# A change to a kernel

A Trainium2 kernel in raw Bass. Each change is traced through the code before it is run; then its result is given, and at the end why.

## The inputs

From the reference program:

~~~python
D_MODEL = 1024
BATCH = 1
SEQ = 512
DEPTH = 1
DEC_BATCH = 8
DEC_SEQ = 4
PAST_LEN = 256
PAGE_SIZE = 128
HEAD_DIM = 64
H_A = 6
H_B = 6
C_GROUPS = 4
C_GROUP_DIM = 64
W_A = H_A * HEAD_DIM
W_B = H_B * HEAD_DIM
W_C = C_GROUPS * C_GROUP_DIM
MIX_WIDTH = W_A + W_B + W_C
IN_WIDTH = 3 * W_A + 3 * W_B + 2 * W_C
MOBA_BLOCK = 256
MOBA_TOPK = 3
MOBA_QBLOCK = 64
SB_QBLOCK = 128
CHUNK = 128
D_FF = 4 * D_MODEL
DEEPNORM_ALPHA = (2 * DEPTH) ** 0.25
DEEPNORM_BETA = (8 * DEPTH) ** -0.25
LN_EPS = 1e-5
kernel_name = 'hymba_moba_stickbreak_gmlp_deepnorm_step'
_drawn_inputs = setup_inputs
def setup_inputs(seed: int = 0) -> dict:
    key = jax.random.key(seed)
    ks = jax.random.split(key, 24)
    n_pages = PAST_LEN // PAGE_SIZE
    n_used = DEC_BATCH * n_pages
    n_pool = n_used + n_used // 4
    f32 = jnp.float32
    nrm = lambda k, shape, s: jax.random.normal(k, shape, f32) * s
    cshape = (DEPTH, n_pool, PAGE_SIZE, H_A, HEAD_DIM)
    cshape_b = (DEPTH, n_pool, PAGE_SIZE, H_B, HEAD_DIM)
    page_table = jax.random.permutation(ks[6], n_pool)[:n_used].astype(jnp.int32).reshape(DEC_BATCH, n_pages)
    w_in = nrm(ks[7], (DEPTH, D_MODEL, IN_WIDTH), D_MODEL ** -0.5)
    col = jnp.arange(IN_WIDTH)
    is_value = ((col >= 2 * W_A) & (col < 3 * W_A)) | ((col >= 3 * W_A + 2 * W_B) & (col < 3 * W_A + 3 * W_B))
    w_in = w_in * jnp.where(is_value, DEEPNORM_BETA, 1.0).astype(f32)
    return {
        'x_prompt': nrm(ks[0], (BATCH, SEQ, D_MODEL), 1.0),
        'x_sample': nrm(ks[1], (DEC_BATCH, DEC_SEQ, D_MODEL), 1.0),
        'cache_k_a': nrm(ks[2], cshape, 1.0),
        'cache_v_a': nrm(ks[3], cshape, 1.0),
        'cache_k_b': nrm(ks[4], cshape_b, 1.0),
        'cache_v_b': nrm(ks[5], cshape_b, 1.0),
        'page_table': page_table,
        'ln_in_g': 1.0 + nrm(ks[8], (D_MODEL,), 0.02),
        'ln_in_b': nrm(ks[9], (D_MODEL,), 0.02),
        'w_in': w_in,
        'w_out': nrm(ks[10], (DEPTH, MIX_WIDTH, D_MODEL), MIX_WIDTH ** -0.5 * DEEPNORM_BETA),
        'w_spatial': nrm(ks[11], (DEPTH, C_GROUPS, CHUNK, CHUNK), CHUNK ** -0.5),
        'b_spatial': 1.0 + nrm(ks[12], (DEPTH, C_GROUPS, CHUNK), 0.1),
        'ln_c_g': 1.0 + nrm(ks[13], (DEPTH, C_GROUPS, C_GROUP_DIM), 0.02),
        'ln_c_b': nrm(ks[14], (DEPTH, C_GROUPS, C_GROUP_DIM), 0.02),
        'ln1_g': 1.0 + nrm(ks[15], (DEPTH, D_MODEL), 0.02),
        'ln1_b': nrm(ks[16], (DEPTH, D_MODEL), 0.02),
        'w_ff1': nrm(ks[17], (DEPTH, D_MODEL, D_FF), D_MODEL ** -0.5 * DEEPNORM_BETA),
        'w_ff2': nrm(ks[18], (DEPTH, D_FF, D_MODEL), D_FF ** -0.5 * DEEPNORM_BETA),
        'ln2_g': 1.0 + nrm(ks[19], (DEPTH, D_MODEL), 0.02),
        'ln2_b': nrm(ks[20], (DEPTH, D_MODEL), 0.02),
    }
def setup_inputs(seed=0):
    import zlib
    import numpy as np
    out = dict(_drawn_inputs(seed))
    spreads = {}
    factors = {'b_spatial': 2.86,
     'ln_c_b': 2.917,
     'ln1_g': 7.824,
     'ln1_b': 7.8,
     'ln2_g': 8.055,
     'ln2_b': 8.361}
    for name, (base, spread) in spreads.items():
        noise = np.random.default_rng([zlib.crc32(name.encode()), seed]).standard_normal(out[name].shape)
        drawn = base * np.exp(spread * noise) if base else spread * noise
        out[name] = __import__('jax').numpy.asarray(drawn.astype(out[name].dtype))
    for name, factor in factors.items():
        out[name] = (out[name] * factor).astype(out[name].dtype)
    return out
~~~

## The kernel

This version passes the check below. Parts that the changes do not touch are left out, as marked.

~~~python
from contextlib import ExitStack
import numpy as np
from concourse import mybir
ALU = mybir.AluOpType
ACT = mybir.ActivationFunctionType
AX_X = mybir.AxisListType.X
F32 = mybir.dt.float32
F32R = mybir.dt.float32r
I32 = mybir.dt.int32
P = 128
D_MODEL = 1024
KT = D_MODEL // P
# ... lines 13 to 15 left out
NS = NB * NQ
T = SEQ + NS
QT = SEQ // P
CUT = NS + 2 * P
WIDE = (T - CUT, CUT)
SAMPLES, PROMPT = slice(0, NS), slice(NS, T)
HD = 64
H = 6
PAIRS = H // 2
W_ATT = H * HD
GROUPS = 4
W_C = GROUPS * HD
PAST = 256
PAGE = 128
PAGES = PAST // PAGE
CHUNK = 128
D_FF = 4 * D_MODEL
SCALE = HD ** -0.5
ALPHA = 2 ** 0.25
EPS = 1e-5
MOBA_BLOCK = 256
MOBA_TOPK = 3
assert max(SEQ, PAST + NQ) <= 2 * MOBA_BLOCK and MOBA_TOPK >= 2
SLOPES = [0.25, 0.0625, 0.015625, 0.00390625, 0.5, 0.125]
NEG = -1e30
SK = PAST + NS
IN_UNITS = 22
OUT_UNITS = D_MODEL // P
FG = 4
NG = D_FF // (P * FG)
FF_UNITS = 2 * NG * FG
UNITS = IN_UNITS + OUT_UNITS + FF_UNITS
STAGE = 2
RING = 4
ITEMS = 2 * PAIRS * QT * 2
K_RING = 8
# ... lines 52 to 57 stand in the diff
def tile_cols(t):
    return SAMPLES if t == QT else slice(NS + P * t, NS + P * (t + 1))
def _pack(*sizes):
    at, out = 0, {}
    for name, cols in sizes:
        out[name] = (at, cols)
        at += cols
    return out, at
CONST, CONSTS = _pack(("ident", P), ("below_neg", P), ("upto", P), ("mean", P))
S_CONST, S_CONSTS = _pack(("s_bias", 2 * SK), ("s_neg", 2 * SK), ("s_head", W_ATT),
                          ("s_pick", 16), ("s_chunk", NS))
S_ROWS = 4 * SK
def hybrid_layer(nc, x_prompt, x_sample, weights, cache_k_a, cache_v_a, cache_k_b, cache_v_b,
                 page_table, ln_cols, w_spatial, b_spatial, lnc_g, lnc_b, ln2_g, ln2_b, consts, s_consts,
                 y_prompt, y_sample, k_a_prompt, v_a_prompt, k_b_prompt, v_b_prompt,
                 k_a_sample, v_a_sample, k_b_sample, v_b_sample, v_c_sample):
    n_pool = cache_k_a.shape[0]
    key_pages = (cache_k_a, cache_k_b)
    value_pages = [c.rearrange("l n p h d -> (l n) p (h d)") for c in (cache_v_a, cache_v_b)]
    x_rows = [x_prompt[0, t * P:(t + 1) * P, :] for t in range(QT)]
    x_rows.append(x_sample.rearrange("b t d -> (b t) d"))
    kv_prompt = [[o.rearrange("l b (t p) h d -> p (l b t) (h d)", p=P) for o in kv]
                 for kv in ((k_a_prompt, v_a_prompt), (k_b_prompt, v_b_prompt))]
    kv_sample = [[o.rearrange("l b t h d -> (l b t) (h d)") for o in kv]
                 for kv in ((k_a_sample, v_a_sample), (k_b_sample, v_b_sample))]
    rows = [P] * QT + [NS]
    with ExitStack() as ctx:
        def sb(name, shape, dt=F32, to=None):
            return (to or ctx).enter_context(nc.sbuf_tensor(name, shape, dt))
        def sem(name):
            return ctx.enter_context(nc.semaphore(name))
        cst = sb("cst", [P, CONSTS])
        h_hi = sb("h_hi", [P, KT, T], F32R)
        h_lo = sb("h_lo", [P, KT, T], F32R)
        m_hi = sb("m_hi", [P, KT, T], F32R)
        m_lo = sb("m_lo", [P, KT, T], F32R)
# ... lines 94 to 103 left out
        id_r = sb("id_r", [P, P], F32R)
# ... lines 105 to 112 left out
        res = sb("res", [P, KT, T])
# ... lines 114 to 220 left out
        half_done = sem("half_done")
        acc_act, acc_dve = sem("acc_act"), sem("acc_dve")
        z_copied, q_copied = sem("z_copied"), sem("q_copied")
        q_stack_hi, q_stack_lo = sem("q_stack_hi"), sem("q_stack_lo")
        k_stack_hi, k_stack_lo = sem("k_stack_hi"), sem("k_stack_lo")
        kv_turned = sem("kv_turned")
        kv_act = sem("kv_act")
        kv_new_ready = sem("kv_new_ready")
        kv_out = [sem(f"kv_out{j}") for j in range(2)]
        s_ready = sem("s_ready")
        row_maxed, max_ready = sem("row_maxed"), sem("max_ready")
        p_written = sem("p_written")
        rsum_inverted = sem("rsum_inverted")
        stick_left = sem("stick_left")
        p_scaled = sem("p_scaled")
        pt_ready, pt_read = sem("pt_ready"), sem("pt_read")
        o_ready = sem("o_ready")
        mhi_ready, m_ready = sem("mhi_ready"), sem("m_ready")
        gelu_done = sem("gelu_done")
        vt_ready, vt_read = sem("vt_ready"), sem("vt_read")
        vt_zero, wbd_zero = sem("vt_zero"), sem("wbd_zero")
        v_steps, v_sq = sem("v_steps"), sem("v_sq")
        g_loaded, wbd_loaded, wsp_ready = sem("g_loaded"), sem("wbd_loaded"), sem("wsp_ready")
        wsp_loaded = sem("wsp_loaded")
        mix_ready = sem("mix_ready")
        mix_steps = sem("mix_steps")
        mix_hi, mix_lo = sem("mix_hi"), sem("mix_lo")
        kp_loaded = [sem(f"kp_loaded{j}") for j in range(K_RING)]
        vp_loaded = [sem(f"vp_loaded{j}") for j in range(8)]
        s_scores_done = sem("s_scores_done")
        s_maxed, s_max_negated = sem("s_maxed"), sem("s_max_negated")
        s_probs_written = sem("s_probs_written")
        s_stick_left = sem("s_stick_left")
        s_scaled = sem("s_scaled")
        s_probs_turned, s_probs_copied = sem("s_probs_turned"), sem("s_probs_copied")
        s_values_done = sem("s_values_done")
        s_own_masked = sem("s_own_masked")
# ... lines 258 to 263 stand in the diff
        sq_done = sem("sq_done")
        var_ready, std_done, rstd_done = sem("var_ready"), sem("std_done"), sem("rstd_done")
        rstd_diagonal, rstd_spread = sem("rstd_diagonal"), sem("rstd_spread")
        scaled = sem("scaled")
        norm1_hi, norm1_lo = sem("norm1_hi"), sem("norm1_lo")
        res_scaled = sem("res_scaled")
        gb_loaded, diag_ready = sem("gb_loaded"), sem("diag_ready")
        y_mean_neg, y_rows_turned, y_rows_copied = sem("y_mean_neg"), sem("y_rows_turned"), sem("y_rows_copied")
        y_gained, y_act_done = sem("y_gained"), sem("y_act_done")
        hid_squared, hid_hi_done, hid_lo_done = sem("hid_squared"), sem("hid_hi_done"), sem("hid_lo_done")
        head_squared, head_hi_done = sem("head_squared"), sem("head_hi_done")
        ln2_loaded = sem("ln2_loaded")
        y_turned = sem("y_turned")
        y_stat, y_aggregated = [sem(f"y_stat{o}") for o in range(QT + 1)], sem("y_aggregated")
        y_std = sem("y_std")
        y_rec = sem("y_rec")
        y_copied = sem("y_copied")
        y_pool_scaled, y_pool_done = sem("y_pool_scaled"), sem("y_pool_done")
        y_centred, y_dve_done = sem("y_centred"), sem("y_dve_done")
        y_written = sem("y_written")
        def x_rows_sb(t):
            return xin[0:rows[t], t, :]
        def x_step(q):
            hf, k = 1 - q // KT, q % KT
            bank = (s_bank[0], s_bank[1], t_bank, o_bank)[q % 4]
            return hf, k, bank[:, 0:WIDE[hf]], q % 3 == 2
        def first_bank(u, hf):
            return acc[:, 2 * (u % 2) + hf if u < 2 else hf, 0:WIDE[hf]]
        def out_bank(q):
            return acc[:, (q + 2) % 4, 0:WIDE[OUT_ORDER[q][0]]]
        def item(n):
            i, s = divmod(n, 8)
            return i, s, s // 2, s % 2, P * (s // 2 + 1)
        OWN = (slice(0, HD), slice(HD, P))
        Q_PARTS = (slice(0, 2 * P), slice(2 * P, SEQ))
        def k_st(i):
            return (m_hi, m_lo)[i % 2][:, 6:8, PROMPT]
        def s_score_bank(gi):
            return t_bank if gi else s_bank[0]
        def pt_bank(n):
            return t_bank[:, :] if n % 2 == 0 else acc[:, 2, :]
        def y_banks(o):
            return ((s_bank[0][:, :], s_bank[1][:, :]), (t_bank[:, :], o_bank[:, :]),
                    (acc[:, 2, :], acc[:, 3, :]))[o % 3]
        def last_bank(q):
            return acc[:, q % (4 if q < KT else 2), 0:WIDE[1 - q // KT]]
        TURNS = [(0, 0), (1, 0), (0, 1), (1, 1), (2, 0), (2, 1), (3, 0), (4, 0), (3, 1), (4, 1)]
        def turned(o, j):
            return TURNS.index((o, j)) + 1
        def keys_of(n):
            slot = K_SLOT[n]
            return k_t0[:, slot] if slot < K_EARLY else k_t[:, slot - K_EARLY]
        def keys_sem(n):
            return kp_loaded[K_SLOT[n]], 16 * PAGES * (K_SLOT[:n].count(K_SLOT[n]) + 1)
        def values_of(gi, b4, pg):
            if (gi, b4) in V_IN_KEYS:
                return keys_of(V_IN_KEYS[gi, b4])[:, pg].rearrange("p c k -> p (c k)")
            if gi == 1:
                return w_raw[:, b4, W_ATT * pg:W_ATT * (pg + 1)]
            return v_pg[:, b4 - 1, pg, :] if b4 else v_pg0[:, pg, :]
        def values_sem(gi, b4):
            return vp_loaded[4 * (gi % 2) + b4], 16 * PAGES * (gi // 2 + 1)
        NORM_TILES = ((2, P), (3, CUT // 3))
        def norm_bank(hf):
            return (t_bank, o_bank)[hf]
        def halves(hf):
            return (slice(CUT, T), slice(0, CUT))[hf]
        block = ctx.enter_context(nc.Block())
        MLP_HEAD = [("up", 0), ("up", 1), ("down", 0)]
        MLP_BODY = [("up", 2), ("down", 1), ("up", 3), ("down", 2)]
        MLP_ROUNDS = (NG - 2) // 2
        MLP_TAIL = [("last", NG - 1)]
# ... lines 336 to 344 stand in the diff
        DVE_END = DVE0 + NG * (UPS + 2 * DOWNS)
        def mlp(eng, segment):
            up = {"unit": FG, "tile": UPS, "act": UPS, "dve": UPS, "up": 1, "down": 0}
            down = {"unit": FG, "tile": DOWNS, "act": 0, "dve": 2 * DOWNS, "up": 0, "down": 1}
            before = [None]
            def run(c, segments):
                for kind, g in segments:
                    segment(kind, g % 2, before[0], c)
                    before[0] = kind
                    c = {k: c[k] + (up if kind == "up" else down)[k] for k in c}
                return c
            c = run({"unit": FF0, "tile": FF0, "act": ACT0, "dve": DVE0, "up": 0, "down": 0}, MLP_HEAD)
            for i in range(MLP_ROUNDS):
                run({k: i * (2 * up[k] + 2 * down[k]) + c[k] for k in c}, MLP_BODY)
            run({k: c[k] + MLP_ROUNDS * (2 * up[k] + 2 * down[k]) for k in c}, MLP_TAIL)
        @block.sync
        def _(sp):
            at, n = CONST["ident"]
            for t in X_ORDER[:2]:
                sp.dma_start(x_rows_sb(t), x_rows[t]).then_inc(x_loaded[t], 16)
            sp.dma_start(cst[:, at:at + n], consts[:, at:at + n]).then_inc(const_loaded, 16)
            sp.dma_start(lnp[:, :, :], ln_cols).then_inc(const_loaded, 16)
            for t in X_ORDER[2:]:
                sp.dma_start(x_rows_sb(t), x_rows[t]).then_inc(x_loaded[t], 16)
            def load_unit(u, slot, count):
                if count is not None:
                    sp.wait_ge(lo_done, count)
                sp.dma_start(w_raw[:, slot, :], weights[u]).then_inc(w_loaded[slot], 16)
            def load_first(u):
                load_unit(u, u % STAGE, u - STAGE + 1 if u >= STAGE else None)
            def load_keys(n):
                y, b = divmod(n, NB)
                for pg in range(PAGES):
                    sp.dma_start(keys_of(n)[:, pg],
                                 key_pages[y][pages[PAGES * b + pg]]).then_inc(keys_sem(n)[0], 16)
# ... lines 380 to 396 left out
            for u in range(8, IN_UNITS + 1):
# ... lines 398 to 403 left out
            for u in range(IN_UNITS + 1, IN_UNITS + RING):
# ... lines 405 to 438 left out
            sp.wait_ge(lo_done, IN_UNITS + RING)
# ... lines 440 to 454 left out
            for u in range(IN_UNITS + RING, FF0):
# ... lines 456 to 482 left out
        def _(pool):
            def lo_part(slot, stage, u):
                pool.wait_ge(hi_done, u - 1)
                for a in range(0, KT * P, 2 * P):
                    part = slice(a, a + 2 * P)
# ... lines 488 to 497 left out
            for a in range(4):
                part = slice(2 * P * a, 2 * P * (a + 1))
# ... lines 500 to 504 left out
            for a in range(4):
                part = slice(2 * P * a, 2 * P * (a + 1))
# ... lines 507 to 510 left out
            def keep_samples(i):
# ... lines 512 to 514 left out
                pool.wait_ge(acc_act, 3 * i + 3)
                pool.wait_ge(acc_dve, 3 * i + 3)
                for h in range(2):
                    r = slice(HD * h, HD * (h + 1))
# ... lines 519 to 522 left out
            for u in range(4, IN_UNITS + RING):
# ... lines 524 to 542 left out
            for u in range(IN_UNITS + RING, FF0):
                pool.wait_ge(hi_done, u - 1)
                pool.tensor_tensor(wo_lo[:, u - IN_UNITS - RING, :], w_raw[:, u % STAGE, :],
                                   wo_hi[:, u - IN_UNITS - RING, :].bitcast(F32), ALU.subtract).then_inc(lo_done, 1)
            for u in range(FF0, FF0 + RING):
                lo_part(u % RING, u % STAGE, u)
            def segment(kind, par, prev, c):
# ... lines 550 to 553 left out
                if c["unit"] == FF0 + FG:
                    pool.wait_ge(norm1_lo, 2 * KT)
                    for k in range(KT):
                        pool.tensor_scalar(res[:, k, :], res[:, k, :], lnp[:, 3, k:k + 1], ALPHA, ALU.add,
# ... lines 558 to 561 left out
            for k in range(KT):
                cols = slice(P * k, P * (k + 1))
                pool.tensor_tensor(w_raw[:, 0, cols], ln2[:, 0, cols], c_("ident"), ALU.mult).then_inc(diag_ready, 1)
            for n in range(6):
                o, j = n // 2, (1, 0)[n % 2]
                r, cols = rows[Y_ORDER[o]], slice(512 * j, 512 * (j + 1))
# ... lines 568 to 571 left out
                pool.tensor_tensor(y, y, ln2[0:r, 1, cols], ALU.add).then_inc(y_pool_done, 1)
        @block.scalar
        def _(act):
            def hi_part(slot, stage, u, used, loaded):
                if used is not None:
                    act.wait_ge(half_done, used)
# ... lines 578 to 595 left out
            def x_own(q):
                hf, k, bank, own = x_step(q)
                if own:
                    act.wait_ge(xt_ready, q + 1)
                    act.activation(x_n[:, k, halves(hf)], bank, ACT.Identity, bias=lnp[:, 1, k:k + 1],
                                   scale=lnp[:, 0, k:k + 1]).then_inc(xn_act, 1)
            def x_high(q):
# ... lines 603 to 607 left out
                act.activation(h_hi[:, k, halves(hf)], x_n[:, k, halves(hf)], ACT.Copy).then_inc(x_hi, 1)
            for o in range(2):
                x_std_step(o)
                x_normal(o, slice(0, D_MODEL))
            x_std_step(2)
            x_normal(2, slice(0, D_MODEL // 2))
            x_normal(2, slice(D_MODEL // 2, D_MODEL))
            x_std_step(3)
            act.wait_ge(const_loaded, 32)
            for q in range(2 * KT):
# ... lines 618 to 620 left out
                if q == 1:
                    x_normal(3, slice(0, D_MODEL))
                if q == 2:
                    x_std_step(4)
                if q == 4:
                    x_normal(4, slice(0, D_MODEL))
# ... lines 627 to 634 left out
            act.activation(id_r[:, :], c_("ident"), ACT.Copy).then_inc(bias_ready, 1)
            act.activation(below_r[:, :], c_("below_neg"), ACT.Copy).then_inc(bias_ready, 1)
            def read_half(u):
                i, j = divmod(u, 3)
                act.wait_ge(half_done, 2 * u + 1 if u >= 3 else (3, 4, 6)[u])
                src = acc[:, 0, 0:WIDE[0]] if u >= 3 else first_bank(u, 0)
                if u >= 18:
                    act.activation(z_c[:, C_TILE[u - 18], halves(0)], src, ACT.Copy).then_inc(acc_act, 1)
# ... lines 643 to 648 left out
                if j == 0:
                    act.activation(z_q[i % 2][:, halves(0)], src, ACT.Copy, scale=SCALE).then_inc(acc_act, 1)
                else:
                    act.activation(z_kv[i % 2][:, j - 1, halves(0)], src, ACT.Copy).then_inc(acc_act, 1)
            def stack_q_hi(i, part):
                cols = Q_PARTS[part]
                act.wait_ge(acc_act, 3 * i + 1)
                act.wait_ge(acc_dve, 3 * i + 1)
# ... lines 657 to 662 left out
            def stack_k_hi(i):
                act.wait_ge(acc_act, 3 * i + 2)
                act.wait_ge(acc_dve, 3 * i + 2)
# ... lines 666 to 707 left out
            for n in range(ITEMS + 4):
# ... lines 709 to 726 left out
                if n == ITEMS + 1:
                    act.wait_ge(acc_act, 20)
                    act.wait_ge(acc_dve, 20)
# ... lines 730 to 762 left out
            act.wait_ge(acc_act, IN_UNITS)
            act.wait_ge(acc_dve, IN_UNITS)
# ... lines 765 to 794 left out
                    act.activation(m_hi[:, 6:8, SAMPLES], z_c[:, 0:2, SAMPLES], ACT.Copy,
                                   scale=1 / ALPHA).then_inc(mix_hi, 1)
            act.wait_ge(s_lo_done, 4)
            act.wait_ge(mix_lo, 2)
            act.wait_ge(samples_written, 16 * 5)
            def hi_out(u):
                act.wait_ge(w_loaded[u % STAGE], 16 * (u // STAGE + 1))
                act.activation(wo_hi[:, u - IN_UNITS - RING, :], w_raw[:, u % STAGE, :], ACT.Copy).then_inc(hi_done, 1)
            def read_out(q):
                hf, m = OUT_ORDER[q]
                act.wait_ge(half_done, 2 * IN_UNITS + q + 1)
                act.activation(res[:, m, halves(hf)], out_bank(q), ACT.Copy).then_inc(acc_act, 1)
            def hi_ff(j):
                u = FF0 + j
                hi_part(u % RING, u % STAGE, u, 2 * IN_UNITS + OUT_ORDER.index((1, j)) + 1, 16 * (u // STAGE + 1))
            def relu_half(j, c):
                act.wait_ge(half_done, 2 * c["tile"] + j + 1)
                act.activation(relu[:, j, halves(0)], acc[:, 2 * (j % 2), 0:WIDE[0]], ACT.Relu).then_inc(acc_act, 1)
            def squares(hf, ks):
                for k in ks:
                    act.wait_ge(centred, KT * hf + k + 1)
                    if hf:
                        act.wait_ge(sq_sums, KT - 1)
                    act.activation(sq[:, k, 0:WIDE[hf]], res[:, k, halves(hf)], ACT.Square).then_inc(sq_done, 1)
            def std(hf):
                act.wait_ge(var_ready, hf + 1)
                n, w = NORM_TILES[hf]
                act.activation(sd_c[0:w, hf, 0:n], norm_bank(hf)[0:w, 0:n], ACT.Sqrt,
                               bias=eps1[0:w, 0:1]).then_inc(std_done, 1)
            def affine(hf, ks):
                for k in ks:
                    act.wait_ge(scaled, KT * hf + k + 1)
                    act.activation(h_hi[:, k, halves(hf)], res[:, k, halves(hf)], ACT.Identity,
                                   bias=lnp[:, 3, k:k + 1]).then_inc(norm1_hi, 1)
            act.wait_ge(eps1_set, 1)
            W0 = IN_UNITS + RING
# ... lines 831 to 837 stand in the diff
            squares(0, range(4, KT))
            read_out(10)
            hi_ff(1)
            read_out(11)
            std(0)
            hi_ff(2)
            read_out(12)
            affine(0, range(0, 3))
            read_out(13)
            affine(0, range(3, 7))
            read_out(14)
            affine(0, range(7, KT))
            hi_ff(3)
            read_out(15)
            def segment(kind, par, prev, c):
                if prev is None:
                    squares(1, range(0, 3))
                    relu_half(0, c)
                    squares(1, range(3, KT))
                    relu_half(1, c)
                    std(1)
                    relu_half(2, c)
                    affine(1, range(KT))
                    relu_half(3, c)
                for j in range(FG):
                    if kind == "up" and prev is not None:
                        act.wait_ge(half_done, (c["tile"] + j) * 2 + 1)
                        act.wait_ge(hid_squared, c["up"] * FG + (j - 3))
                        act.activation(relu[:, j, halves(0)], acc[:, 2 * (j % 2), 0:WIDE[0]],
                                       ACT.Relu).then_inc(acc_act, 1)
                    u = c["unit"] + j
                    if kind == "last":
                        continue
                    if isinstance(u, int) and u + RING >= UNITS:
                        continue
# ... lines 873 to 895 left out
        def _(dve):
# ... lines 897 to 913 left out
            def x_value(q):
                hf, k, bank, other = x_step(q)
                if not other:
                    dve.wait_ge(xt_ready, q + 1)
                    dve.tensor_scalar(x_n[:, k, halves(hf)], bank, lnp[:, 0, k:k + 1], lnp[:, 1, k:k + 1],
                                      ALU.mult, ALU.add).then_inc(xn_dve, 1)
            def x_rest(q):
# ... lines 921 to 926 left out
                dve.tensor_tensor(h_lo[:, k, halves(hf)], x_n[:, k, halves(hf)],
                                  h_hi[:, k, halves(hf)].bitcast(F32), ALU.subtract).then_inc(x_lo, 1)
# ... lines 929 to 948 left out
            def read_half(u):
                i, j = divmod(u, 3)
                dve.wait_ge(half_done, 2 * u + 2 if u >= 3 else (1, 2, 5)[u])
                src = acc[:, 1, 0:WIDE[1]] if u >= 3 else first_bank(u, 1)
                if u >= 18:
                    dve.tensor_copy(z_c[:, C_TILE[u - 18], halves(1)], src).then_inc(acc_dve, 1)
# ... lines 955 to 960 left out
                if j == 0:
                    dve.tensor_scalar(z_q[i % 2][:, halves(1)], src, SCALE, None, ALU.mult).then_inc(acc_dve, 1)
                else:
                    dve.tensor_copy(z_kv[i % 2][:, j - 1, halves(1)], src).then_inc(acc_dve, 1)
# ... lines 965 to 1074 left out
            dve.tensor_reduce(v_s[:, 0, :], vg, AX_X, ALU.add).then_inc(v_steps, 1)
# ... lines 1076 to 1081 left out
            dve.tensor_reduce(v_s[:, 1, :], vall, AX_X, ALU.add).then_inc(v_steps, 1)
# ... lines 1083 to 1087 left out
            def mix(j, cols, src, at, parts, width):
# ... lines 1089 to 1092 left out
                dve.tensor_tensor(tj, src.rearrange("p (c t) -> p c t", t=width), row, ALU.add).then_inc(mix_steps, 1)
# ... lines 1094 to 1099 left out
            for gi in range(1, 5):
# ... lines 1101 to 1109 left out
                dst = slice(16 * grp, 16 * (grp + 1))
# ... lines 1111 to 1114 left out
                if gi == 1:
                    dve.wait_ge(g_loaded, 16 * (2 + GROUPS))
                    for j, op in enumerate((ALU.mult, ALU.add)):
# ... lines 1118 to 1127 left out
                    for j in range(2):
                        mix(j, SAMPLES, s_bank[1][:, 64 + NS * j:64 + NS * (j + 1)], 2 * SEQ + NS * j, NB, NQ)
                if gi == 3:
                    mix_rest(2, SAMPLES)
            def centre(hf, ks):
                dve.wait_ge(mean_ready, hf + 1)
                for k in ks:
                    dve.tensor_tensor(res[:, k, halves(hf)], res[:, k, halves(hf)], s_bank[hf][:, 0:WIDE[hf]],
                                      ALU.subtract).then_inc(centred, 1)
            def spread_factor(hf):
                n, w = NORM_TILES[hf]
                dve.wait_ge(std_done, hf + 1)
                dve.reciprocal(rstd_c[0:w, hf, 0:n], sd_c[0:w, hf, 0:n]).then_inc(rstd_done, 1)
                dve.wait_ge(rstd_done, hf + 1)
                for c in range(n):
                    dve.tensor_scalar(rstd_d[0:w, hf, c, 0:w], c_("ident", w, 0, w), rstd_c[0:w, hf, c:c + 1],
                                      float(D_MODEL), ALU.mult, ALU.mult).then_inc(rstd_diagonal, 1)
            def normed(hf, k):
                dve.scalar_tensor_tensor(res[:, k, halves(hf)], res[:, k, halves(hf)], lnp[:, 2, k:k + 1],
                                         norm_bank(hf)[:, 0:WIDE[hf]], ALU.mult, ALU.mult).then_inc(scaled, 1)
            def h1_rest(hf, k):
                dve.wait_ge(norm1_hi, KT * hf + k + 1)
                dve.scalar_tensor_tensor(h_lo[:, k, halves(hf)], res[:, k, halves(hf)], lnp[:, 3, k:k + 1],
                                         h_hi[:, k, halves(hf)].bitcast(F32), ALU.add, ALU.subtract).then_inc(norm1_lo, 1)
            def res_part(hf):
                return lambda k: res[:, k, halves(hf)]
            def sq_part(k, width):
                return sq[:, k, 0:width]
            def add_up(total, part, hf, k, counter):
                if k == 0:
                    return
                if k > 1:
                    dve.wait_ge(counter, (KT - 1) * hf + k - 1)
                first = part(0) if k == 1 else total[:, halves(hf)]
                dve.tensor_tensor(total[:, halves(hf)], first, part(k), ALU.add).then_inc(counter, 1)
            dve.wait_ge(samples_written, 16 * 5)
# ... lines 1164 to 1170 stand in the diff
            for k in range(KT + 2):
                if k < KT:
                    centre(0, range(k, k + 1))
                if k >= 2:
                    dve.wait_ge(sq_done, k - 1)
                    add_up(sq_sum, lambda i: sq_part(i, WIDE[0]), 0, k - 2, sq_sums)
            for q in range(KT + 1, KT + 4):
                sum_in(q)
            spread_factor(0)
            dve.wait_ge(rstd_spread, 1)
            for k in range(KT + 2):
                if k < KT:
                    normed(0, k)
                if k >= 2:
                    h1_rest(0, k - 2)
                if k in (1, 5, 9):
                    sum_in(KT + 4 + k // 4)
            sum_in(2 * KT - 1)
            for k in range(KT + 2):
                if k < KT:
                    centre(1, range(k, k + 1))
                if k >= 2:
                    dve.wait_ge(sq_done, KT + k - 1)
                    add_up(sq_sum, lambda i: sq_part(i, WIDE[1]), 1, k - 2, sq_sums)
            spread_factor(1)
            dve.wait_ge(rstd_spread, 2)
            for k in range(KT + 2):
                if k < KT:
                    normed(1, k)
                if k >= 2:
                    h1_rest(1, k - 2)
            def up_tile(j, par, cols, sq_sem, sq_count, hi_sem, hi_count):
                dve.tensor_tensor(hid[:, j % 2, cols], relu[:, j, cols], relu[:, j, cols], ALU.mult).then_inc(sq_sem, 1)
                dve.wait_ge(sq_sem, sq_count)
                dve.tensor_copy(m_hi[:, FG * par + j, cols], hid[:, j % 2, cols]).then_inc(hi_sem, 1)
                dve.wait_ge(hi_sem, hi_count)
# ... lines 1207 to 1225 left out
            def norm2_centre(o, j):
                cols = slice(512 * j, 512 * (j + 1))
                dve.scalar_tensor_tensor(y_n[:, o, cols], y_banks(o)[j], y_mv[:, o, 0:1], ln2[:, 0, cols],
                                         ALU.subtract, ALU.mult).then_inc(y_centred, 1)
            def norm2_finish(o, j, centred_count):
                cols = slice(512 * j, 512 * (j + 1))
                dve.wait_ge(y_centred, centred_count)
                dve.scalar_tensor_tensor(y_n[:, o, cols], y_n[:, o, cols], y_rs[:, o:o + 1], ln2[:, 1, cols],
                                         ALU.mult, ALU.add).then_inc(y_dve_done, 1)
            def segment(kind, par, prev, c):
                if kind == "up" and prev is None:
                    def first_half(j):
                        dve.wait_ge(acc_act, c["act"] + j + 1)
                        up_tile(j, par, halves(0), head_squared, j + 1, head_hi_done, j + 1)
                    def relu_second(j):
                        dve.wait_ge(half_done, 2 * c["tile"] + UPS + j + 1)
                        dve.tensor_scalar(relu[:, j, halves(1)], acc[:, 2 * (j % 2) + 1, 0:WIDE[1]], 0.0, None,
                                          ALU.max).then_inc(acc_dve, 1)
# ... lines 1244 to 1246 left out
                    for j in range(UPS):
# ... lines 1248 to 1251 left out
                        dve.wait_ge(acc_dve, c["dve"] + j + 1)
                        up_tile(j, par, halves(1), hid_squared, j + 1, hid_hi_done, j + 1).then_inc(hid_lo_done, 1)
                elif kind == "up":
                    for j in range(UPS):
                        done = c["up"] * FG + (j + 1)
                        dve.wait_ge(half_done, (c["tile"] + j) * 2 + 2)
                        dve.tensor_scalar(relu[:, j, halves(1)], acc[:, 2 * (j % 2) + 1, 0:WIDE[1]], 0.0, None,
                                          ALU.max).then_inc(acc_dve, 1)
                        dve.wait_ge(acc_act, c["act"] + (j + 1))
                        dve.wait_ge(acc_dve, c["dve"] + (j + 1))
                        up_tile(j, par, slice(0, T), hid_squared, done, hid_hi_done, done).then_inc(hid_lo_done, 1)
                elif kind == "down":
                    for m in range(DOWNS):
                        for hf in range(2):
                            dve.wait_ge(half_done, (c["tile"] + m) * 2 + (hf + 1))
                            if c["down"] == 0 and hf == 0:
                                dve.wait_ge(res_scaled, m + 1)
                            dve.tensor_tensor(res[:, m, halves(hf)], res[:, m, halves(hf)],
                                              acc[:, 2 * (m % 2) + hf, 0:WIDE[hf]], ALU.add).then_inc(acc_dve, 1)
                else:
                    for q in range(2 * DOWNS):
# ... lines 1273 to 1275 left out
                        dve.wait_ge(half_done, c["tile"] * 2 + q + 1)
                        dve.tensor_tensor(res[:, m, halves(hf)], res[:, m, halves(hf)],
                                          last_bank(q), ALU.add).then_inc(acc_dve, 1)
# ... lines 1279 to 1306 left out
        def _(pe):
# ... lines 1308 to 1325 left out
            def product(wh, wl, slot, cols, hi, lo, ks, out, hf, part=slice(None), fresh=True):
                work = [(k, pas) for k in range(len(ks)) for pas in range(3)]
                for k, pas in work[part]:
                    w = (wh, wh, wl)[pas]
                    x = (hi, lo, hi)[pas]
                    last = k == len(ks) - 1 and pas == 2
                    mm = pe.matmul(out, w[:, slot, cols(k)], x[:, ks[k], halves(hf)],
                                   start=(fresh and k == 0 and pas == 0), stop=last)
                    if last:
                        mm.then_inc(half_done, 1)
            def cols(k):
                return slice(P * k, P * (k + 1))
            def in_unit(u, c):
                if c == 0:
                    pe.wait_ge(lo_done, u + 1)
                    if u:
                        pe.wait_ge(acc_act, u)
                if c == 4 and u:
                    pe.wait_ge(acc_dve, u)
                hf = c // 4
                product(w_hi, w_lo, u % RING, cols, h_hi, h_lo, range(KT), acc[:, hf, 0:WIDE[hf]], hf,
                        slice(6 * (c % 4), 6 * (c % 4 + 1)))
            def first_unit(u, q):
                hf, k, _, _ = x_step(q)
                product(w_hi, w_lo, u, cols, h_hi, h_lo, range(KT), first_bank(u, hf), hf, slice(3 * k, 3 * k + 3))
# ... lines 1351 to 1378 left out
            pe.wait_ge(acc_dve, 1)
            for q in range(KT):
                first_unit(2, q)
            pe.wait_ge(acc_act, 1)
# ... lines 1383 to 1385 left out
            def scores(n):
# ... lines 1387 to 1403 left out
                else:
                    pe.matmul(out[:, 0:L], q[:, 0, :], k, start=True, stop=False)
                    pe.matmul(out[:, 0:L], q[:, 1, :], k, start=False, stop=False)
                    pe.matmul(out[:, L - P:L], id_r[:, :], below_r[:, :], start=False, stop=True).then_inc(s_ready, 1)
# ... lines 1408 to 1415 left out
            def values(n):
# ... lines 1417 to 1422 left out
                for kb in range(t + 1):
                    for hh in range(2):
                        r = slice(HD * hh, HD * (hh + 1))
# ... lines 1426 to 1428 left out
            def turn_kv(i, s):
                src = z_kv[i % 2]
                if s == 0:
                    pe.wait_ge(acc_act, 3 * i + 3)
                    pe.wait_ge(acc_dve, 3 * i + 3)
# ... lines 1434 to 1444 left out
            def s_scores(gi):
# ... lines 1446 to 1458 left out
                pe.matmul(bank[:, 0:SK], id_r[:, :], sb_r[:, gi, :], start=True, stop=False)
                for new in range(2):
                    for p in range(PAIRS):
                        for b4 in range(4):
                            out = bank[32 * b4:32 * (b4 + 1), slice(PAST, SK) if new else slice(0, PAST)]
                            keys = k_new[y][:, p, :] if new else keys_of(4 * gi + b4)[:, :, p, :]
                            mm = pe.matmul(out, qbd[y][:, 4 * grp + b4, p, :], keys, start=False,
                                           stop=(new == 1 and p == PAIRS - 1), tile_position=(0, 32 * b4))
                mm.then_inc(s_scores_done, 1)
            fill = [(u, c) for u in range(3, IN_UNITS) for c in range(8)]
            for n in range(ITEMS + 4):
                i, s = divmod(n, 8)
                if n < ITEMS:
                    if s == 0:
                        pe.wait_ge(acc_act, 3 * i + 2)
                        pe.wait_ge(acc_dve, 3 * i + 2)
                    scores(n)
                for uc in fill[3 * n:3 * n + 1]:
                    in_unit(*uc)
                if 2 <= n < ITEMS + 2:
                    turn_probs(n - 2)
                if n == ITEMS + 1:
                    s_scores(0)
                if n == ITEMS + 2:
                    s_scores(1)
                for uc in fill[3 * n + 1:3 * n + 2]:
                    in_unit(*uc)
                if n >= 4 and n % 4 == 2:
                    values(n - 5)
                    values(n - 3)
                if n < ITEMS and s < 3:
                    turn_kv(i, s)
                for uc in fill[3 * n + 2:3 * n + 3]:
                    in_unit(*uc)
            def out_half(q, ks=range(KT)):
# ... lines 1494 to 1506 stand in the diff
            def mean_step(hf):
                over_partitions(hf, s_bank[hf], r_sum, r_sums, mean_ready)
            def var_step(hf):
                n, w = NORM_TILES[hf]
                pe.wait_ge(sq_sums, (KT - 1) * (hf + 1))
                for c in range(n):
                    at = halves(hf).start + w * c
                    mm = pe.matmul(norm_bank(hf)[0:w, c:c + 1], sq_sum[:, at:at + w], c_("mean", P, 0, 1),
                                   start=True, stop=True)
                mm.then_inc(var_ready, 1)
            def spread_step(hf):
                n, w = NORM_TILES[hf]
                pe.wait_ge(rstd_diagonal, n + (2 if hf else 0))
                for c in range(n):
                    mm = pe.matmul(norm_bank(hf)[:, w * c:w * (c + 1)], c_("mean", w), rstd_d[0:w, hf, c, 0:w],
                                   start=True, stop=True)
                mm.then_inc(rstd_spread, 1)
            pe.wait_ge(m_ready, 2 * PAIRS - 1)
            out_half(0, range(0, 3))
            pe.wait_ge(m_ready, 2 * PAIRS)
            pe.wait_ge(gelu_done, 1)
            pe.wait_ge(acc_act, IN_UNITS)
            pe.wait_ge(acc_dve, IN_UNITS)
            for t in range(QT):
                for ct in range(2):
                    mm = pe.transpose(acc[:, t // 2, W_C * (t % 2) + P * ct:W_C * (t % 2) + P * (ct + 1)],
                                      z_c[:, 2 + ct, tile_cols(t)], ident(P))
            mm.then_inc(vt_ready, 1)
            def turn_s_probs(g):
                pe.wait_ge(s_probs_written, g + 1)
                if g >= 2:
                    pe.wait_ge(s_scaled, g + 1)
                if g:
                    pe.wait_ge(s_probs_copied, 2 * g)
                pe.transpose(o_bank[:, 0:P], s_prob[:, 0:P], ident(P))
                pe.transpose(o_bank[:, P:2 * P], s_prob[:, P:2 * P], ident(P))
                pe.transpose(o_bank[0:NS, 2 * P:3 * P], s_prob[:, 2 * P:SK], ident(P)).then_inc(s_probs_turned, 1)
            def s_values(g):
# ... lines 1545 to 1548 left out
                for pg in range(PAGES + 1):
                    for b4 in range(4):
                        if pg == 0:
                            pe.wait_ge(*values_sem(g, b4))
                        r = slice(32 * b4, 32 * (b4 + 1))
# ... lines 1554 to 1628 left out
            def up_half(j, hf, part=slice(None)):
                product(w_hi, w_lo, (FF0 + j) % RING, cols, h_hi, h_lo, range(KT),
                        acc[:, 2 * (j % 2) + hf, 0:WIDE[hf]], hf, part)
            def down_half(j, mj, par, out, hf):
                product(w_hi, w_lo, (FF0 + j) % RING, lambda f: slice(2 * P * f + P * mj, 2 * P * f + P * (mj + 1)),
                        m_hi, m_lo, [FG * par + f for f in range(FG)], out, hf)
            def segment(kind, par, prev, c):
                first = (0, 2) if prev == "down" else (1, 1)
                if kind == "up" and prev is None:
                    for hf in range(2):
                        for j in range(UPS):
                            if hf == 0:
                                pe.wait_ge(lo_done, c["unit"] + j + 1)
                            if j < 2:
                                pe.wait_ge(acc_act, c["act"] - (1 if j + hf == 0 else 0))
                            else:
                                pe.wait_ge(*((acc_act, c["act"] + j - 1) if hf == 0 else (acc_dve, c["dve"] + j - 1)))
                            if j == 0:
                                for kk in range(KT):
                                    pe.wait_ge(norm1_lo, KT * hf + kk + 1)
                                    for jj in range(hf + 1):
                                        up_half(jj, hf, slice(3 * kk, 3 * kk + 3))
# ... lines 1651 to 1654 left out
                            elif hf == 0 and j == 2:
                                up_half(j, hf, slice(0, 12))
                                var_step(1)
                                up_half(j, hf, slice(12, 24))
# ... lines 1659 to 1661 left out
                elif kind == "up":
                    for j in range(UPS):
                        pe.wait_ge(lo_done, c["unit"] + (j + 1))
                        a, d = (j - 1, j - 1) if j else (-first[0], -first[1])
                        pe.wait_ge(acc_act, c["act"] + a)
                        pe.wait_ge(acc_dve, c["dve"] + d)
                        for hf in range(2):
                            up_half(j, hf)
                elif kind == "down":
                    pe.wait_ge(hid_lo_done, (c["down"] + 1) * FG)
                    for j in range(FG):
                        pe.wait_ge(lo_done, c["unit"] + (j + 1))
                        for mj in range(2):
                            m = 2 * j + mj
                            a, d = (0, 2 * (m - 1)) if m else (-first[0], -first[1])
                            pe.wait_ge(acc_act, c["act"] + a)
                            pe.wait_ge(acc_dve, c["dve"] + d)
                            for hf in range(2):
                                down_half(j, mj, par, acc[:, 2 * (m % 2) + hf, 0:WIDE[hf]], hf)
                else:
                    pe.wait_ge(hid_lo_done, (c["down"] + 1) * FG)
                    for q in range(2 * DOWNS):
# ... lines 1684 to 1686 left out
                        if q <= KT:
                            pe.wait_ge(acc_dve, c["dve"] + (q - 3 if q >= 4 else 0 if q >= 2 else -2))
                        else:
                            pe.wait_ge(acc_dve, c["dve"] + q - 1)
                        down_half(m // 2, m % 2, par, last_bank(q), hf)
                        if q in (5, 6):
                            pe.wait_ge(acc_dve, c["dve"] + 4)
                            turn_stream(q - 5, 0)
                        if q == KT:
                            pe.wait_ge(acc_dve, c["dve"] + KT)
# ... lines 1697 to 1701 left out
                        if q == KT + 5:
                            pe.wait_ge(acc_dve, c["dve"] + KT + 4)
# ... lines 1704 to 1707 left out
            def turn_stream(o, j, ms=range(4)):
                t = Y_ORDER[o]
                for m in ms:
                    mm = pe.transpose(y_banks(o)[j][0:rows[t], P * m:P * (m + 1)],
                                      res[:, 4 * j + m, tile_cols(t)], ident(P))
# ... lines 1713 to 1715 left out
            pe.wait_ge(acc_dve, DVE_END - 1)
            for o in (3, 4):
                turn_stream(o, 1, range(3))
            pe.wait_ge(acc_dve, DVE_END)
# ... lines 1720 to 1723 left out
            for j in range(2):
                for m in range(4):
                    pe.matmul(acc[:, 2 + j, P * m:P * (m + 1)], res[:, 4 * j + m, tile_cols(Y_ORDER[3])],
# ... lines 1727 to 1826 left out
~~~

## The check

Each version is built for the chip and then run in the instruction-level simulator with its race detector on. The run must end, and the outputs must be finite and agree with the reference within bounds. A version can fail by a data race, a semaphore race, a deadlock, NaN or inf, wrong values, a read of memory that it has not written, or a refusal by the build. The simulator fills memory that was never written with NaN and refuses most reads of bytes that still belong to an earlier tile. The race detector takes semaphore waits and drains, with what follows from them, as order. Queue order serves between TensorE's matmuls and transposes, except in the row-tile case below; on another engine it does not order a compute instruction's write after an earlier compute instruction's read, whatever the distance. It also counts as data races, when nothing orders them, two engines on one PSUM bank and 32-partition quadrant, reads included; two matmuls from different row tiles of one tiling mode into one bank and quadrant; and two Pool instructions in which different Q7 cores both read or both write the same 16 partitions, the cores being counted from each operand's start partition. A wait on an engine's compute instruction covers its earlier compute instructions. Most reads of SBUF or PSUM bytes last written under another tensor's name are refused, padding included.

## Change 1, to the kernel above

~~~diff
--- before.py
+++ after.py
@@ -52,6 +52,7 @@
 K_EARLY = 2
 K_SLOT = (*range(8), 2, 3, 4, 5, 6, 7, 2, 3)
 V_IN_KEYS = {(1, 2): 0, (1, 3): 1, (3, 0): 0, (3, 1): 1, (3, 2): 4, (3, 3): 5}
+DVE_OUT = 4
 X_ORDER = (QT, *range(QT))
 C_TILE = (2, 3, 0, 1)
 Y_ORDER = (0, 1, QT, 2, 3)
@@ -258,6 +259,7 @@
         s_picked = sem("s_picked")
         s_hi_done, s_lo_done = sem("s_hi_done"), sem("s_lo_done")
         samples_written = sem("samples_written")
+        x_added = sem("x_added")
         r_sums, sq_sums = sem("r_sums"), sem("sq_sums")
         mean_ready = sem("mean_ready")
         centred = sem("centred")
@@ -336,9 +338,9 @@
         UPS, DOWNS = FG, KT
         FF0 = IN_UNITS + OUT_UNITS
         def act_reads(n):
-            return min(n, IN_UNITS) + 2 * max(0, n - IN_UNITS)
+            return min(n, IN_UNITS) + (0 if n <= IN_UNITS else 2 * KT - DVE_OUT)
         def dve_reads(n):
-            return min(n, IN_UNITS)
+            return min(n, IN_UNITS) + (0 if n <= IN_UNITS else DVE_OUT)
         OUT_ORDER = [(0, m) for m in range(RING)] + [(1, 0)] + [(0, m) for m in range(RING, KT)] \
             + [(1, m) for m in range(1, KT)]
         ACT0, DVE0 = act_reads(FF0), dve_reads(FF0)
@@ -831,7 +833,6 @@
             for q in range(KT + 1):
                 if q in (0, 2, 4, 6):
                     hi_out(W0 + q // 2)
-                read_out(q)
             hi_ff(0)
             squares(0, range(0, 4))
             read_out(9)
@@ -1164,7 +1165,15 @@
             dve.wait_ge(s_lo_done, 4)
             def sum_in(q):
                 hf, m = OUT_ORDER[q]
-                dve.wait_ge(acc_act, IN_UNITS + q + 1)
+                if q >= DVE_OUT:
+                    dve.wait_ge(acc_act, IN_UNITS + q + 1 - DVE_OUT)
+                else:
+                    r = res[:, m, halves(hf)]
+                    dve.wait_ge(half_done, 2 * IN_UNITS + q + 1)
+                    dve.tensor_tensor(r, out_bank(q), h_hi[:, m, halves(hf)].bitcast(F32), ALU.add).then_inc(acc_dve, 1)
+                    dve.wait_ge(acc_dve, IN_UNITS + q + 1)
+                    dve.tensor_tensor(r, r, h_lo[:, m, halves(hf)].bitcast(F32), ALU.add).then_inc(x_added, 1)
+                    dve.wait_ge(x_added, q + 1)
                 add_up(r_sum, res_part(hf), hf, m, r_sums)
             for q in range(KT + 1):
                 sum_in(q)
@@ -1494,13 +1503,16 @@
                 hf, m = OUT_ORDER[q]
                 if ks[0] == 0:
                     pe.wait_ge(lo_done, IN_UNITS + m + 1)
-                    if q >= 4:
-                        pe.wait_ge(acc_act, IN_UNITS + q - 3)
-                    pe.matmul(out_bank(q), id_r[:, :], h_hi[:, m, halves(hf)], start=True, stop=False)
-                    pe.matmul(out_bank(q), id_r[:, :], h_lo[:, m, halves(hf)], start=False, stop=False)
+                    if 4 <= q < DVE_OUT + 4:
+                        pe.wait_ge(acc_dve, IN_UNITS + q - 3)
+                    if q >= DVE_OUT + 4:
+                        pe.wait_ge(acc_act, IN_UNITS + q - 3 - DVE_OUT)
+                    if q >= DVE_OUT:
+                        pe.matmul(out_bank(q), id_r[:, :], h_hi[:, m, halves(hf)], start=True, stop=False)
+                        pe.matmul(out_bank(q), id_r[:, :], h_lo[:, m, halves(hf)], start=False, stop=False)
                 wh, wl, slot = (w_hi, w_lo, (IN_UNITS + m) % RING) if m < RING else (wo_hi, wo_lo, m - RING)
                 product(wh, wl, slot, cols, m_hi, m_lo, range(KT), out_bank(q), hf,
-                        slice(3 * ks[0], 3 * (ks[-1] + 1)), fresh=False)
+                        slice(3 * ks[0], 3 * (ks[-1] + 1)), fresh=q < DVE_OUT)
             def over_partitions(hf, bank, total, ready, done):
                 pe.wait_ge(ready, (KT - 1) * (hf + 1))
                 pe.matmul(bank[:, 0:WIDE[hf]], c_("mean"), total[:, halves(hf)], start=True, stop=True).then_inc(done, 1)
~~~

### Trace

1. The hunks, in order.
 - Constant `DVE_OUT = 4`: no memory.
 - New semaphore `x_added`.
 - `act_reads` and `dve_reads`: the counts beyond the 22 input units. `ACT0` and `DVE0` follow from them.
 - ScalarE: `read_out(q)` leaves the loop over `range(KT + 1)`. It touches `out_bank(q)`, `res[:, m]` and `acc_act`.
 - VectorE `sum_in`: for q < 4, two adds from PSUM, `h_hi` and `h_lo` into `res`, with `acc_dve` and `x_added`. For q >= 4, a wait on `acc_act` shifted by four.
 - TensorE `out_half`: bank-reuse waits are split between `acc_dve` and `acc_act`. The identity matmuls run only for q >= 4, and `fresh=q < DVE_OUT` is passed.

2. Constants. KT = 8, IN_UNITS = 22, OUT_UNITS = 8, so FF0 = 30. `act_reads(30)` = 22 + (16 - 4) = 34 and `dve_reads(30)` = 22 + 4 = 26. Formerly these were 22 + 16 = 38 and 22. The intended split is thus four output halves read on VectorE and twelve on ScalarE. `OUT_ORDER` has 4 + 1 + 4 + 7 = 16 entries: q = 0..3 are (0,0)..(0,3), q = 4 is (1,0), q = 5..8 are (0,4)..(0,7), and q = 9..15 are (1,1)..(1,7).

3. TensorE accumulation. For q < 4, does the first matmul set `start`? `product` gives `start=(fresh and k == 0 and pas == 0)`. With `ks=range(0, 3)` at q = 0 the slice is 0:9 and holds k = 0, pas = 0, so the start falls there. The later part of q = 0 holds k >= 3 and has no start, so it accumulates. For q >= 4 the identity matmul over `h_hi` starts the group and `fresh` is False. The accumulate flags are consistent.

4. TensorE bank reuse. `out_bank(q)` is `acc[:, (q + 2) % 4]`: q = 0 uses bank 2, q = 1 bank 3, q = 2 bank 0, q = 3 bank 1, and q = 4 bank 2 again. At q = 4 the wait is `acc_dve` >= 22 + 1 = 23, which the VectorE add of q = 0 supplies. At q = 7 it is 26, from q = 3. At q = 8 it is `acc_act` >= 22 + 8 - 3 - 4 = 23, meant to be the ScalarE read of q = 4. At q = 15 it is 30, meant for the read of q = 11. These counts suit a ScalarE that reads q = 4..15 in order.

5. VectorE adds. `dve.wait_ge(half_done, 45 + q)` covers the product into the bank. The first add takes one PSUM tensor and one SBUF tensor, so it keeps the one-PSUM-input rule that the Trainium skill's PSUM page states. Its output is fp32 `res` in SBUF. `h_hi` and `h_lo` were written for the input projection, whose finished matmuls consumed them, and `half_done` follows from those. The same-engine dependency on `res` is closed by `dve.wait_ge(acc_dve, IN_UNITS + q + 1)`: 23 at q = 0 and 26 at q = 3. The second add is closed by `x_added` >= q + 1 before `add_up`. With m = 0, `add_up` returns; with m = 1 it reads parts 0 and 1, both already waited on. The four VectorE halves close cleanly.

6. Does the missing SBUF traffic for `res` matter in those four? The rows (0,0)..(0,3) are now written by VectorE rather than by ScalarE, so `centre` reads written bytes there. The question that stays is who writes the other rows.

7. ScalarE. After the change the loop reads: for q in 0..8, `hi_out(W0 + q // 2)` at q = 0, 2, 4, 6, and nothing else. Then `hi_ff(0)`, `squares(0, range(0, 4))`, `read_out(9)`, `squares(0, range(4, KT))`, `read_out(10)`, and so on to `read_out(15)`. The removed line served all of q = 0..8. VectorE took over only q = 0..3. Does another printed line read q = 4..8? `sum_in(4)` only waits on `acc_act`, and no other `read_out` call names 4 to 8. Five halves, (1,0) and (0,4)..(0,7), have no reader. ScalarE has seven reads against the twelve in `act_reads`.

8. The counter by hand. Before the output part ScalarE waits `acc_act` >= 22, and the increments so far are the 22 input reads. In `hi_out` it increments `hi_done` only. `hi_ff(0)` waits `half_done` >= 44 + 4 + 1 = 49, which is the product of q = 4. TensorE reaches it, since q = 4 needs only `acc_dve` 23. So `hi_ff(0)` can go on, given its weights. The next instruction is in `squares(0, range(0, 4))`: `act.wait_ge(centred, 1)`.

9. Who raises `centred`? `centre(0, range(k, k + 1))` on VectorE, behind the whole loop `for q in range(KT + 1): sum_in(q)`. In that loop q = 0..3 pass. At q = 4 the wait is `acc_act` >= 22 + 4 + 1 - 4 = 23. The value is 22. The next `acc_act` increment in ScalarE's program is the one in `read_out(9)`, which stands after `squares(0, range(0, 4))`. So VectorE waits for 23 and ScalarE waits for `centred` 1, each behind the other.

10. Could TensorE or Pool break the circle? TensorE at q = 8 waits `acc_act` >= 23 as well and stops there. Neither engine increments `acc_act` in the printed lines, and `centred` is raised only in VectorE's `centre`. `mean_ready` needs `r_sums` 7, which needs `sum_in(8)`. Nothing in the circle is timing dependent.

11. Anything met earlier? The operands are legal, the new semaphore is used only on VectorE, and no printed access before the stop is left unordered. The unread rows of `res` would only matter past the stop. The forecast is a certain hang on every schedule: VectorE at `acc_act` 23, ScalarE at `centred` 1, TensorE at `acc_act` 23.

Verdict before the run: it deadlocks (chance of passing: 3 in 100).

### Result

The version deadlocked.

~~~text
DeadlockException: Deadlock detected!
simulate(): machine quiescent with 62 timeline(s) still parked — deadlock:
  core 0 I-1901: parked on SemWait { wait: SyncWait { sync_type: semaphore, id: 205, ant_name: Some("centred"), wait_mode: sem_ge_imm, wait_value: Some(1), wait_reg: None }, receive_overhead_ns: 8 }
  core 0 I-2995: parked on SemWait { wait: SyncWait { sync_type: semaphore, id: 131, ant_name: Some("acc_act"), wait_mode: sem_ge_imm, wait_value: Some(23), wait_reg: None }, receive_overhead_ns: 11 }
  core 0 I-426: parked on SemWait { wait: SyncWait { sync_type: semaphore, id: 129, ant_name: Some("lo_done"), wait_mode: sem_ge_imm, wait_value: Some(32), wait_reg: None }, receive_overhead_ns: 0 }
[cut]
~~~

## Trying a fix

Steps 7 to 9 found this: I-1901 at `centred` 1 fits ScalarE's `squares`, I-2995 at `acc_act` 23 fits a waiter for the missing read of q = 4. I-426 at `lo_done` 32 is likely downstream; the list is cut. ScalarE must read q = 4 to 8 again.

~~~diff
--- before.py
+++ after.py
@@ -834,4 +834,6 @@
                 if q in (0, 2, 4, 6):
                     hi_out(W0 + q // 2)
+                if q >= DVE_OUT:
+                    read_out(q)
             hi_ff(0)
             squares(0, range(0, 4))
~~~

ScalarE then reads q = 4 to 15, twelve halves, so `acc_act` ends at 34 as `ACT0` says, and the reads of q = 4 to 8 stand before `squares`. Every `acc_act` wait for q >= 4 matches its half. The remaining risk is that all four `hi_out` calls no longer stand between reads of the first halves, and that left-out lines bind `res` or `wo_hi` to earlier memory. Chance of passing: 88 in 100.

The patched version passed the check.

The pass confirms that the restored reads end the deadlock; the patched version was not run on a chip. It cures the fault, brings back no wait but the one on `half_done` inside each `read_out`, and keeps VectorE's four halves. On `hi_out` the forecast is loose: the call at q = 6 still stands between `read_out(5)` and `read_out(6)`. Whether left-out lines bind `res` or `wo_hi` to earlier memory stayed open, and `lo_done` being downstream was a guess.

## Why change 1 failed

The rule comes from the code: a semaphore count must be reached by increments that do not lie behind its own waiter. Before the change, the unconditional `read_out(q)` in ScalarE's loop gave the increments for q = 0 to 8, which VectorE needs before it can raise `centred`, ahead of `squares`.

A chip would hang too: the waits are in the program itself, and the Trainium skill's page on debugging hangs names unsatisfiable semaphore waits as a cause.

The trace in hindsight. The forecast of a deadlock was right, and steps 7 to 9 decided it. The recounts hold: seven reads remain against twelve, `hi_ff(0)` waits `half_done` for 49, and q = 8 on TensorE waits `acc_act` for 23. The message confirms `centred` 1 and an `acc_act` 23, but the printed part does not show that both VectorE and TensorE stand there. The pass of the patched version bears out steps 3 to 5 in the simulator. The trace named no second fault, and none showed.

To carry over. When part of one engine's loop moves to another engine, list every trip that the deleted call served and match it with a new or kept call. Then check that each shifted count is reached by an increment that does not stand behind its own waiter.
